# A change to a kernel

A Trainium2 kernel in Tile. Each change is traced through the code before it is run; then its result is given, and at the end why.

## The inputs

From the reference program:

~~~python
D_MODEL = 1024
BATCH = 1
SEQ = 256
DEPTH = 1
HEAD_DIM = 64
W_BR = D_MODEL // 2
N_BRANCH = 3
H_A = W_BR // HEAD_DIM
MOBA_BLOCK = 256
MOBA_TOPK = 3
MOBA_QCHUNK = 32
DIL_PAIRS = ((128, 1), (512, 4), (2048, 16))
N_DIL = len(DIL_PAIRS)
H_B = W_BR // HEAD_DIM
DIL_QCHUNK = 64
H_C = W_BR // HEAD_DIM
KV_C = 2
SWA_WINDOW = 128
N_BUCKETS = 32
REL_MAX_DIST = 2048
H_TOT = H_A + N_DIL * H_B + H_C
OFF_A = 0
OFF_B = H_A
OFF_C = H_A + N_DIL * H_B
EPS = 1e-6
NEG_INF = -1e30
SPLIT_SIZES = ([W_BR] * 4
               + [N_DIL * W_BR] * 3 + [W_BR]
               + [W_BR, KV_C * HEAD_DIM, KV_C * HEAD_DIM, W_BR]
               + [N_BRANCH * D_MODEL])
C_IN = int(sum(SPLIT_SIZES))
SPLIT_POINTS = [int(v) for v in np.cumsum(SPLIT_SIZES)[:-1]]
D_MIX = D_MODEL
ATTN_HEADS = (D_MIX // 2) // HEAD_DIM
ATTN_DIM = ATTN_HEADS * HEAD_DIM
CONV_DIM = D_MIX - ATTN_DIM
CONV_K = 3
IDX_HEADS = 8
IDX_DIM = 64
IDX_SCALE = (IDX_DIM ** -0.5) * (IDX_HEADS ** -0.5)
def setup_inputs(seed=0):
    out = dict(first_inputs(seed))
    for name, value in second_inputs(seed + 1).items():
        if name != "x":
            out[name + "_2"] = value
    return out
def setup_inputs(seed=0):
    import zlib
    import numpy as np
    out = dict(_drawn_inputs(seed))
    spreads = {}
    factors = {'ln_g': 3.984,
     'qk_g': 5.259,
     'sinks': 56.136,
     'norm1_g_2': 8.825,
     'q_norm_g_2': 64.0,
     'k_norm_g_2': 64.0,
     'kidx_norm_g_2': 48.888,
     'norm2_g_2': 8.0,
     'w_router_2': 3.931,
     'router_bias_2': 8.0,
     'w1_2': 3.971,
     'w3_2': 3.718,
     'w2_2': 3.7,
     'ws1_2': 3.541,
     'ws3_2': 3.36,
     'ws2_2': 3.353}
    for name, (base, spread) in spreads.items():
        noise = np.random.default_rng([zlib.crc32(name.encode()), seed]).standard_normal(out[name].shape)
        drawn = base * np.exp(spread * noise) if base else spread * noise
        out[name] = __import__('jax').numpy.asarray(drawn.astype(out[name].dtype))
    for name, factor in factors.items():
        out[name] = (out[name] * factor).astype(out[name].dtype)
    return out
~~~

## The kernel

This version passes the check below. Parts that the changes do not touch are left out, as marked.

~~~python
import math
from contextlib import ExitStack
import numpy as np
import concourse.bacc as bacc
import concourse.bass as bass
import concourse.tile as tile
from concourse import mybir
from concourse.bass_utils import run_bass_kernel_spmd
F32 = mybir.dt.float32
F32R = mybir.dt.float32r
I32 = mybir.dt.int32
AF = mybir.ActivationFunctionType
OP = mybir.AluOpType
AX = mybir.AxisListType
PSUM = bass.MemoryType.PSUM
DRAM = bass.MemoryType.DRAM
S = 256
D = 1024
KD = 8
NE = 64
# ... lines 21 to 27 left out
def layer1_columns():
# ... lines 29 to 31 left out
    def add(name, c, idx):
        names.append((name, c))
        cols.append(idx[256 * c:256 * c + 256])
# ... lines 35 to 44 left out
    for c in range(2):
        for g in range(3):
            add(f"qb{g}", c, QB + 512 * g + n(512))
            add(f"kb{g}", c, KB + 512 * g + n(512))
            add(f"vb{g}", c, VB + 512 * g + n(512))
        add("gb", c, GB + n(512))
    for m in range(4):
        for i in range(3):
# ... lines 53 to 59 stand in the diff
L2_WAIT, L2_IDX, L2_SEL, L2_GAP = 0, 2, 1, (0, 0)
L2_OFF = {"xc": 0, "bg": 512, "cg": 1024, "q": 1536, "k": 2048, "v": 2560, "qi": 3072}
def constants():
    c = {}
    j = np.arange(NREL)
    dist = 255 - j
    dc = np.maximum(dist, 0)
    lr = (np.log(np.maximum(dc, 1).astype(np.float32) / np.float32(16))
# ... lines 68 to 108 left out
for _n, _w in (("ln_g", 8), ("n1", 8), ("n2", 8), ("qkg", 6), ("qn", 1), ("kn", 1), ("kin", 1), ("conv", 12),
               ("c", 8), ("b_ada", 48), ("sink", 8), ("rb", 64), ("q16", 16), ("k16", 16), ("ki16", 16),
# ... lines 111 to 119 left out
def pack_inputs(i):
    i = {k: np.asarray(v) for k, v in i.items()}
    a = {}
    a["xT"] = pk(i["x"][0].T).reshape(128, KD * S)
# ... lines 124 to 132 left out
    a["w_in2"] = np.stack([pk(w2[:, L2_OFF[n] + 256 * c:L2_OFF[n] + 256 * c + 256]).reshape(128, -1)
                           for n, c in L2_NAMES])
# ... lines 135 to 137 left out
    def w13(w1, w3):
        e = w1.shape[0]
        z = np.concatenate([w1, w3], 2)
        return np.ascontiguousarray(z.reshape(e, KD, 128, 512).transpose(0, 2, 1, 3)).reshape(e, 128, -1)
# ... lines 142 to 152 left out
    vec = np.concatenate([
# ... lines 154 to 162 left out
    a["vec"] = np.ascontiguousarray(vec)
# ... lines 164 to 167 left out
class Build:
# ... lines 169 to 172 left out
    def rot(self, pool, shape, dt, tag, bufs):
        i = self.turn.get(tag, 0)
        self.turn[tag] = (i + 1) % bufs
        return pool.tile(shape, dt, tag=f"{tag}_{i}", name=tag, bufs=1)
    def debug(self, name, t, at=None):
# ... lines 178 to 180 left out
    def copy(self, out, in_):
        self.flip ^= 1
        if self.flip:
            self.nc.scalar.activation(out, in_, AF.Copy)
# ... lines 185 to 191 left out
    def fetch(self, src):
        n = src.shape[-1]
        raw = self.rot(self.wp, [128, 2048], F32, "raw", 3)[:, 0:n]
        self.last_load = self.nc.sync.dma_start(raw, src).ins
        return raw
    def split(self, raw):
        n = raw.shape[-1]
        hi = self.rot(self.wp, [128, 2048], F32R, "wh", 3)[:, 0:n]
        lo = self.rot(self.wp, [128, 2048], F32R, "wl", 3)[:, 0:n]
        with self.behind(self.hold):
            self.last_split = (self.nc.scalar.activation(hi, raw, AF.Copy).ins,
                               self.nc.vector.tensor_tensor(lo, raw, hi, OP.subtract).ins)
        return hi, lo
    def prime(self):
        a = self.a
        self.todo = ([a["w_in"][i] for i in range(len(L1_NAMES))] + [a["w_branch"][m] for m in range(8)]
                     + [a["w_out"][m] for m in range(4)] + [a["w_in2"][i] for i in range(len(L2_NAMES))]
# ... lines 209 to 212 left out
    def weight(self):
        if self.todo:
            self.ready.append(self.split(self.fetch(self.todo.pop(0))))
        return self.ready.pop(0)
    def rsqrt(self, src, n, mul, dst, e=None):
        nc = self.nc
        e = e or nc.vector
        v = self.tiny.tile([128, 16], F32, tag="rv", name="rv")[:, 0:n]
        y = self.tiny.tile([128, 16], F32, tag="ry", name="ry")[:, 0:n]
        t = self.tiny.tile([128, 16], F32, tag="rt", name="rt")[:, 0:n]
        e.tensor_scalar(v, src, mul, EPS, OP.mult, OP.add)
        e.tensor_scalar(y.bitcast(I32), v.bitcast(I32), -0.5, 0x5F3759DF, OP.mult, OP.add)
        if e is nc.vector:
            for it in range(3):
                o = dst if it == 2 else y
# ... lines 228 to 230 left out
        else:
            for it in range(3):
                o = dst if it == 2 else y
# ... lines 234 to 237 left out
    def pst(self, shape, tag):
        t = self.rot(self.ps, [128, 512], F32, tag, 2)
        n = int(np.prod(shape[1:]))
        v = t[0:shape[0], 0:n]
        if len(shape) == 3:
            v = v.rearrange("p (a b) -> p a b", a=shape[1])
        return v
# ... lines 245 to 247 left out
    def vec(self, n):
        lo, hi = VEC[n]
        return self.vecs[:, lo:hi]
    def small(self, shape, dt, tag, bufs=1):
        return self.mo.tile(shape, dt, tag=tag, name=tag, bufs=bufs)
    def s2(self, name, dt=F32, shape=(128, 2, S)):
        return self.s2p.tile(list(shape), dt, tag="s2", name=name)
    def wk(self, shape, tag, bufs, dt=F32):
        return self.rot(self.work, shape, dt, tag, bufs)
    def ss_add(self, ss, m):
        nc = self.nc
        sq = self.s2("sqx")
        nc.scalar.activation(sq, self.x[:, 2 * m:2 * m + 2, :], AF.Square)
        nc.vector.tensor_tensor(sq[:, 0, :], sq[:, 0, :], sq[:, 1, :], OP.add)
        for qt in range(2):
            nc.tensor.matmul(ss[:, qt, :], sq[:, 0, 128 * qt:128 * qt + 128], self.ones2, start=m == 0 and qt == 0,
                             stop=m == 3, skip_group_check=True)
    def ss_bc(self, ss):
        nc = self.nc
        r = self.tiny.tile([128, 4], F32, tag="rr", name="rr")
        self.rsqrt(ss.rearrange("p a b -> p (a b)"), 4, 1.0 / D, r)
        bc = self.pst([128, S], "O")
        for qt in range(2):
            nc.tensor.matmul(bc[:, 128 * qt:128 * qt + 128], r[:, 2 * qt:2 * qt + 1].to_broadcast([128, 128]),
                             self.vec("ident"))
        return bc
# ... lines 274 to 278 left out
    def proj_fm(self, wH, wL, xs, order=range(KD), slot=None, tag="mm"):
        ps = self.pst([128, 2, S], tag)
        for t in range(2):
            for n, k in enumerate(order):
                c = k * 256 + 128 * t
                xH, xL = xs(k)
                self.mm3(ps[:, t, :], wH[:, c:c + 128], wL[:, c:c + 128], xH, xL, n == 0, n == KD - 1)
# ... lines 286 to 288 left out
    def proj_tm(self, wH, wL, xs, slot=None):
        ps = self.pst([128, 2, S], "mm")
        for t in range(2):
            for k in range(KD):
                c = k * 256
                xH, xL = xs(k)
                ts = slice(128 * t, 128 * t + 128)
                self.mm3(ps[:, t, :], xH[:, ts], xL[:, ts], wH[:, c:c + 256], wL[:, c:c + 256], k == 0, k == KD - 1)
# ... lines 297 to 299 left out
    def proj_tm0(self, wH, wL, xs, slot):
        nc = self.nc
        ps = self.pst([128, 2, S], "mm")
        for part in range(2):
            for k in range(KD):
                w = slice(256 * k, 256 * k + 256)
                xH, xL = xs(k)
                for t in range(2):
                    ts = slice(128 * t, 128 * t + 128)
                    if part:
                        nc.tensor.matmul(ps[:, t, :], xH[:, ts], wL[:, w], start=False, stop=k == KD - 1,
                                         skip_group_check=True)
                    else:
                        nc.tensor.matmul(ps[:, t, :], xH[:, ts], wH[:, w], start=k == 0 and t == 0, stop=False,
                                         skip_group_check=True)
                        nc.tensor.matmul(ps[:, t, :], xL[:, ts], wH[:, w], start=False, stop=False,
                                         skip_group_check=True)
# ... lines 317 to 319 left out
    def head_norm(self, ps, nh, e=None):
        nc = self.nc
        sq = self.wk([128, 2 * S], "sq", 2)[:, 0:2 * nh * 64]
        nc.scalar.activation(sq.rearrange("p (t f) -> p t f", t=2), ps, AF.Square)
        ss = self.tiny.tile([128, 8], F32, tag="hss", name="hss")[:, 0:2 * nh]
        nc.vector.tensor_reduce(ss, sq.rearrange("p (h d) -> p h d", d=64), AX.X, OP.add)
        r = self.tiny.tile([128, 8], F32, tag="hr", name="hr")[:, 0:2 * nh]
        self.rsqrt(ss, 2 * nh, 1.0 / 64, r, e)
        return r
    def to_fm(self, src, nj):
        nc = self.nc
        tp = self.pst([128, nj, S], "T")
        for j in range(nj):
            for t in range(2):
                nc.tensor.transpose(tp[:, j, 128 * t:128 * t + 128], src[:, t, 128 * j:128 * j + 128],
                                    self.vec("ident"))
# ... lines 336 to 349 left out
    def later(self, d, f):
        self.agenda.setdefault(self.now + d, []).append(f)
    def attn(self, groups, load_tb, sinks, done):
# ... lines 353 to 356 left out
        st = {}
        def qk(g):
            q, k, v = groups[g]
            if g == 0:
                for half in range(2):
                    st["m", half] = self.tiny.tile([128, 2, 4], F32, tag="am", name="am", bufs=4)
                    st["s", half] = self.tiny.tile([128, 2, 4], F32, tag="as", name="as", bufs=4)
                    st["t", half] = self.tiny.tile([128, 4], F32, tag="at", name="at", bufs=4)
            tb = load_tb(g)
            ss = [self.pst([128, 384], "S") for half in range(2)]
            for half in range(2):
                nc.tensor.matmul(ss[half][:, 0:256], q[hs[half], 128:256], k[hs[half], 0:256])
            for half in range(2):
                nc.tensor.matmul(ss[half][:, 256:384], q[hs[half], 0:128], k[hs[half], 0:128])
            for half in range(2):
                m = st["m", half]
                sp = st["sp", half, g] = self.wk([128, 384], "sp", SP_BUFS)
                for qt, (lo, hi) in enumerate(parts):
# ... lines 375 to 380 left out
                    nc.vector.tensor_tensor_reduce(sp[:, lo:hi], ss[half][:, lo:hi], tb(half, qt), 1.0, init, OP.add,
# ... lines 382 to 388 left out
        def softmax(half):
            m, s, tot, sink = st["m", half], st["s", half], st["t", half], sinks[half]
            for g in range(G):
                for qt, (lo, hi) in enumerate(parts):
                    p = st["sp", half, g][:, lo:hi]
                    nc.scalar.activation(p, p, AF.Exp, bias=m[:, qt, G - 1:G], scale=-1.0,
                                         accum_out=s[:, qt, g:g + 1])
            if sink is not None:
                for qt in range(2):
                    nc.vector.tensor_tensor(tot[:, 2 + qt:3 + qt], m[:, qt, 0:1], sink, OP.subtract)
# ... lines 399 to 401 left out
            elif G > 1:
                nc.vector.tensor_reduce(tot[:, 0:2], s[:, :, 0:G], AX.X, OP.add)
# ... lines 404 to 406 left out
            for g in range(G):
                for qt, (lo, hi) in enumerate(parts):
                    p = st["sp", half, g]
                    nc.vector.tensor_scalar(p[:, lo:hi], p[:, lo:hi], tot[:, qt:qt + 1], None, OP.mult)
        def pt(g):
            for half in range(2):
                p = st["sp", half, g]
                t = self.pst([128, 384], "T")
                nc.tensor.transpose(t[:, 128:256], p[:, 0:128], self.vec("ident"))
                nc.tensor.transpose(t[:, 256:384], p[:, 128:256], self.vec("ident"))
                nc.tensor.transpose(t[:, 0:128], p[:, 256:384], self.vec("ident"))
                st["pt", half, g] = self.wk([128, 384], "pts", PTS_BUFS)
                self.copy(st["pt", half, g], t)
        def pv(g):
            v = groups[g][2]
            if g == 0:
                st["o"] = self.pst([128, S], "O")
            o = st["o"]
            for half in range(2):
                nc.tensor.matmul(o[hs[half], 0:256], v(half, 0), st["pt", half, g][:, 0:256], start=g == 0, stop=False,
                                 skip_group_check=True)
            for half in range(2):
                nc.tensor.matmul(o[hs[half], 128:256], v(half, 1), st["pt", half, g][:, 256:384], start=False,
                                 stop=g == G - 1, skip_group_check=True)
# ... lines 431 to 434 left out
    def run(self):
        tc, nc, a = self.tc, self.nc, self.a
        with ExitStack() as es:
            ent = es.enter_context
            self.const = ent(tc.tile_pool(name="const", bufs=1))
            self.tiny = ent(tc.tile_pool(name="tiny", bufs=3))
            self.mo = ent(tc.tile_pool(name="mo", bufs=1))
            self.wp = ent(tc.tile_pool(name="wp", bufs=3))
            self.ps = ent(tc.tile_pool(name="ps", bufs=2, space=PSUM))
            self.dram = ent(tc.tile_pool(name="dram", bufs=1, space=DRAM))
            self.vecs = self.const.tile([128, VECW], F32, tag="vecs", name="vecs")
            nc.sync.dma_start(self.vecs, a["vec"])
            self.x = self.const.tile([128, KD, S], F32, tag="x", name="x")
            xT = a["xT"].rearrange("p (a b) -> p a b", a=KD)
# ... lines 449 to 454 left out
            self.ada = self.const.tile([128, 48], F32, tag="ada", name="ada")
            with ExitStack() as es1:
                ent1 = es1.enter_context
                self.hp = ent1(tc.tile_pool(name="hp", bufs=1))
                self.work = ent1(tc.tile_pool(name="work", bufs=2))
                self.s2p = ent1(tc.tile_pool(name="s2p", bufs=S2_BUFS))
                self.hH = self.hp.tile([128, KD, S], F32R, tag="hH", name="hH")
                self.hL = self.hp.tile([128, KD, S], F32R, tag="hL", name="hL")
# ... lines 463 to 466 left out
            with tc.tile_pool(name="moe", bufs=1, reuse_waits="tile") as self.mp:
                self.moe()
    def xs(self, k):
        return self.hH[:, k, :], self.hL[:, k, :]
    def ada_piece(self):
# ... lines 472 to 476 left out
        raw = self.wk([128, KD, 128], "ada", 2)
        with self.tc.issue_after(self.last_load):
            nc.sync.dma_start(raw, self.a["w_ada"][m].rearrange("p (a b) -> p a b", a=KD))
        with self.behind(self.hold_ada):
            nc.gpsimd.tensor_tensor(raw, raw, self.silc.unsqueeze(2).to_broadcast([128, KD, 128]), OP.mult)
        for n in (4, 2, 1):
            nc.gpsimd.tensor_tensor(raw[:, 0:n, :], raw[:, 0:n, :], raw[:, n:2 * n, :], OP.add)
        def fin():
            ps = self.pst([128, 2], "T")
            nc.tensor.matmul(ps, raw[:, 0, :], self.ones2)
            nc.vector.tensor_tensor(self.ada[:, m:m + 1], ps[:, 0:1], self.vec("b_ada")[:, m:m + 1], OP.add)
        self.later(3, fin)
    def layer1(self):
        tc, nc, a = self.tc, self.nc, self.a
        x, hH, hL = self.x, self.hH, self.hL
        self.ada_n = 0
        rr = self.s2("rel_a", shape=(128, 512))
        re = self.s2("rel_b", shape=(128, 512))
        rm = self.s2("rel_c", shape=(128, 512))
# ... lines 496 to 500 left out
        ss = self.pst([128, 2, 2], "O")
        for m in range(4):
            self.ss_add(ss, m)
        bc = self.ss_bc(ss)
        for k in range(KD):
            hn = self.wk([128, S], "hn", 4)
            nc.vector.scalar_tensor_tensor(hn, x[:, k, :], self.vec("ln_g")[:, k:k + 1], bc, OP.mult, OP.mult)
            i0 = nc.scalar.activation(hH[:, k, :], hn, AF.Copy)
            i2 = i1 if k else None
            i1 = (nc.gpsimd if k % 2 == 0 else nc.vector).tensor_tensor(hL[:, k, :], hn, hH[:, k, :], OP.subtract)
# ... lines 511 to 513 left out
        th = self.small([128, 8], F32, "silt")
        nc.scalar.activation(th, self.vec("c"), AF.Tanh, scale=0.5)
        nc.vector.tensor_scalar(th, th, 0.5, 0.5, OP.mult, OP.add)
        nc.vector.tensor_tensor(self.silc, th, self.vec("c"), OP.mult)
        gq = self.small([128, 6], F32, "gq")
        nc.vector.tensor_scalar(gq, self.vec("qkg"), -0.125, None, OP.mult)
        nsink = self.small([128, 8], F32, "nsink")
        nc.vector.tensor_scalar(nsink, self.vec("sink"), -1.0, None, OP.mult)
        def tb_load(row, step):
            t = self.wk([128, 2, 256], "tb", 3)
# ... lines 524 to 526 left out
        T = {}
        br = {}
        GI = {"qa": 0, "ka": 1, "qb": 2, "kb": 3, "qc": 4}
        def qk_chunk(name, c, ps):
            isq = name[0] == "q"
            r = self.head_norm(ps, 4)
            qn = self.wk([128, 2, S], "qn", 2)
# ... lines 534 to 536 left out
            dst = T[name, c] = self.s2(name)
            def fin():
                tp = self.to_fm(qn, 2)
                gi = GI[name[:2]]
                if isq:
                    nc.scalar.activation(dst.rearrange("p j (t f) -> p (j t) f", t=2),
                                         tp.rearrange("p j (t f) -> p (j t) f", t=2)[:, :, ::-1], AF.Copy,
                                         scale=gq[:, gi:gi + 1])
                else:
                    nc.scalar.activation(dst, tp, AF.Copy, scale=self.vec("qkg")[:, gi:gi + 1])
            return fin
        def kvc_chunk(ps):
            kv = T["kvc"] = self.s2("kvc")
            self.copy(kv[:, 1, :].rearrange("p (t f) -> p t f", t=2), ps[:, :, 128:256])
            r = self.head_norm(ps[:, :, 0:128], 2)
            qn = self.wk([128, 2, S], "qn", 2)
# ... lines 553 to 556 left out
            def fin():
                tp = self.to_fm(qn, 1)
                nc.scalar.activation(kv[:, 0:1, :], tp, AF.Copy, scale=self.vec("qkg")[:, 5:6])
            return fin
        def chunk(name, c):
            wH, wL = self.weight()
            kind = name[:2]
            if kind in ("va", "vb"):
                ps = self.proj_tm(wH, wL, self.xs, self.slot)
                T[name, c] = self.s2(name)
                self.copy(T[name, c], ps)
            elif kind in ("qa", "ka", "qb", "kb", "qc"):
                proj = self.proj_tm0 if name == "qa" and c == 0 else self.proj_tm
                ps = proj(wH, wL, self.xs, self.slot)
                self.later(1, qk_chunk(name, c, ps))
            elif name == "kvc":
                ps = self.proj_tm(wH, wL, self.xs, self.slot)
                self.later(1, kvc_chunk(ps))
            elif name in ("ga", "gb", "gc"):
                ps = self.proj_fm(wH, wL, self.xs, slot=self.slot)
                t = self.wk([128, 2, S], "sq", 2)
                nc.scalar.activation(t, ps, AF.Tanh, scale=0.5)
                T[name, c] = self.s2(name)
                nc.vector.scalar_tensor_tensor(T[name, c], t, 1.0, ps, OP.add, OP.mult)
            else:
                ps = self.proj_fm(wH, wL, self.xs, slot=self.slot)
                T[name, c] = self.s2(name)
                nc.scalar.activation(T[name, c], ps, AF.Tanh, scale=0.5)
        def merge(i, j):
            def f(o):
                name, c = ("ga", "gb", "gc")[i], j // 2
                if (i, c) not in br:
                    br[i, c] = (self.s2("bH", F32R), self.s2("bL", F32R))
                bH, bL = br[i, c]
                t = self.wk([128, S], "hn", 4)
# ... lines 592 to 594 left out
                nc.scalar.activation(bH[:, j % 2, :], t, AF.Copy)
                nc.vector.tensor_tensor(bL[:, j % 2, :], t, bH[:, j % 2, :], OP.subtract)
# ... lines 597 to 618 left out
        for ci, (name, c) in enumerate(L1_NAMES):
            if ci == 2:
                with tc.issue_after(self.last_mm):
                    eps = self.pst([40, NREL], "T")
# ... lines 623 to 640 left out
        for m in range(8):
            wH, wL = self.weight()
            mg = self.wk([128, S], "hn", 4)
            for i in (0, 2, 1):
                ps = self.pst([128, S], ("mm", "T", "S")[i])
                for kk in range(4):
                    c = (4 * i + kk) * 128
                    bH, bL = br[i, kk // 2]
                    self.mm3(ps, wH[:, c:c + 128], wL[:, c:c + 128], bH[:, kk % 2, :], bL[:, kk % 2, :], kk == 0,
                             kk == 3)
                g = T[f"gate{i}", m // 2][:, m % 2, :]
                if i == 0:
                    nc.vector.scalar_tensor_tensor(mg, g, 1.0, ps, OP.add, OP.mult)
                else:
                    t = self.wk([128, S], "hn", 4)
                    nc.vector.scalar_tensor_tensor(t, g, 1.0, ps, OP.add, OP.mult)
                    nc.vector.tensor_tensor(mg, mg, t, OP.add)
# ... lines 658 to 663 stand in the diff
            for t in range(2):
# ... lines 665 to 670 stand in the diff
        pi = self.small([128, 2], I32, "rp_i")
        nc.gpsimd.dma_start(pi, self.a["pos"])
        pf = self.small([128, 2], F32, "rp_f")
        nc.vector.tensor_copy(pf, pi)
        ang = self.small([128, 2, 8], F32, "rp_a")
        for t in range(2):
            nc.vector.tensor_scalar(ang[:, t, :], self.cm("freq"), pf[:, t:t + 1], None, OP.mult)
        magic = 12582912.0
# ... lines 679 to 682 left out
        for dst, shift in ((Sn, 0.0), (C, 0.25)):
# ... lines 684 to 693 left out
            nc.scalar.activation(dst, r, AF.Sin)
        self.rope = {}
        for name in ("i", "q16", "k16", "ki16"):
            tc_ = self.small([128, 2, 16], F32, "rc" + name)
            ts_ = self.small([128, 2, 16], F32, "rs" + name)
            for half in range(2):
# ... lines 700 to 705 left out
                else:
                    g = self.vec(name).unsqueeze(1).to_broadcast([128, 2, 16])
# ... lines 708 to 711 left out
        for name in ("qn", "kn", "kin"):
            g = self.small([128, 1], F32, "rg" + name)
            nc.vector.tensor_scalar(g, self.vec(name), self.cm("nropem"), self.cm("ropem"), OP.mult, OP.add)
# ... lines 715 to 717 left out
    def rope_apply(self, qn, name, nh):
        nc = self.nc
        C, Sn = (z.unsqueeze(2).to_broadcast([128, 2, nh, 16]) for z in self.rope[name])
        sw = self.tiny.tile([128, 2, 4, 16], F32, tag="rsw", name="rsw", bufs=1)[:, :, 0:nh, :]
        for half in range(2):
            o = slice(8 * half, 8 * half + 8)
            w = slice(8 - 8 * half, 16 - 8 * half)
            nc.vector.tensor_tensor(sw[:, :, :, o], qn[:, :, :, w], Sn[:, :, :, o], OP.mult)
# ... lines 726 to 737 stand in the diff
            t = self.wk([128, S], "hn", 4)
            b = self.ada[:, ada0 + k:ada0 + k + 1]
            nc.vector.scalar_tensor_tensor(t, x[:, k, :], sc[:, k:k + 1], bc, OP.mult, OP.mult)
# ... lines 741 to 746 stand in the diff
        tc, nc, a = self.tc, self.nc, self.a
        x = self.x
        T = {}
        kw = self.s2("kiwi", shape=(128, 512))
# ... lines 751 to 757 stand in the diff
                w = (kw, kw2)[k // 4]
                nc.tensor.matmul(ps[:, t, :], h[k][:, 128 * t:128 * t + 128], w[:, 72 * (k % 4):72 * (k % 4) + 72],
                                 start=k == 0 and t == 0, stop=k == KD - 1, skip_group_check=True)
        wi = self.small([128, 2, 8], F32, "wi")
        nc.scalar.activation(wi, ps[:, :, 64:72], AF.Copy, scale=(64 ** -0.5) * (8 ** -0.5))
        r = self.head_norm(ps[:, :, 0:64], 1)
        kn = self.wk([128, 2, S], "qn", 2)[:, :, 0:128].rearrange("p t (u d) -> p t u d", d=64)
        nc.vector.tensor_tensor(kn, ps[:, :, 0:64].unsqueeze(2).to_broadcast([128, 2, 2, 64]),
                                r.unsqueeze(2).unsqueeze(3).to_broadcast([128, 2, 2, 64]), OP.mult)
        self.rope_apply(kn, "ki16", 2)
        ki = self.s2("ki")[:, 0, :]
        def fin_ki():
            tp = self.to_fm(kn.rearrange("p t u d -> p t (u d)"), 1)
            nc.scalar.activation(ki, tp[:, 0, :], AF.Copy, scale=self.rgain["kin"])
        self.later(1, fin_ki)
        mix = {}
        def mixed(k, src):
            c = k // 2
            if c not in mix:
                mix[c] = (self.s2("mH", F32R), self.s2("mL", F32R))
# ... lines 778 to 784 stand in the diff
                nc.vector.tensor_tensor(u, ps, cv["xc"], OP.mult)
                o = self.s2("cvo")
                cw = self.vec("conv")
                for t in range(2):
                    j = 2 * c + t
                    nc.vector.tensor_scalar(o[:, t, :], u[:, t, :], cw[:, 8 + j:9 + j], None, OP.mult)
                    nc.vector.scalar_tensor_tensor(o[:, t, 1:S], u[:, t, 0:S - 1], cw[:, 4 + j:5 + j], o[:, t, 1:S],
                                                   OP.mult, OP.add)
                    nc.vector.scalar_tensor_tensor(o[:, t, 2:S], u[:, t, 0:S - 2], cw[:, j:j + 1], o[:, t, 2:S],
                                                   OP.mult, OP.add)
                    nc.vector.tensor_tensor(o[:, t, :], o[:, t, :], cv["bg"][:, t, :], OP.mult)
                    mixed(j, o[:, t, :])
            return f
        def chunk(name, c):
            wH, wL = self.weight()
            if name in ("q", "k", "v", "qi"):
                proj = self.proj_tm0 if name == "qi" and c == 0 else self.proj_tm
                ps = proj(wH, wL, self.xs, self.slot)
                dst = T[name, c] = self.s2(name)
                if name == "v":
                    self.copy(dst, ps)
                    return
                qn = self.wk([128, 2, S], "qn", 2)
                if name == "qi":
# ... lines 809 to 811 left out
                else:
                    nc.scalar.activation(qn, ps, AF.Copy)
# ... lines 814 to 819 left out
                def fin():
                    nc.scalar.activation(dst, self.to_fm(qn, 2), AF.Copy, scale=gain)
                self.later(L2_LAG[name], fin)
                return
            ps = self.proj_fm(wH, wL, self.xs, slot=self.slot)
            if name == "cg":
                conv(c)(ps)
                return
            cv[name] = self.s2(name)
            self.copy(cv[name], ps)
        sm = self.s2("score", shape=(128, 512)), self.s2("mask", shape=(128, 512))
        score, mask = (z[:, 0:384] for z in sm)
        def index_head(hd):
            j, half = hd // 2, hd % 2
            hs = slice(64 * half, 64 * half + 64)
            q = T["qi", j // 2][:, j % 2, :]
            ps = self.pst([128, 384], "S")
            nc.tensor.matmul(ps[:, 0:256], q[hs, 128:256], ki[hs, :])
            nc.tensor.matmul(ps[:, 256:384], q[hs, 0:128], ki[hs, 0:128])
            rl = self.wk([128, 384], "sp", SP_BUFS)
# ... lines 840 to 847 left out
        def select(n):
            if n == 0:
                nc.vector.tensor_tensor(score, score, self.cm("causal"), OP.subtract)
                self.debug("score", score)
            m8 = self.tiny.tile([128, 8], F32, tag="m8", name="m8")
# ... lines 853 to 855 left out
                nc.vector.match_replace(score[:, lo:hi], m8, score[:, lo:hi], -3.0e38)
            if n == 3:
                nc.vector.tensor_scalar(mask, score, -2.0e38, BIG, OP.is_gt, OP.mult)
                nc.vector.tensor_tensor(mask, mask, self.cm("causal"), OP.max)
        def heads(j):
            c, jj = j // 2, j % 2
            vs = lambda half: slice(128 * jj + 64 * half, 128 * jj + 64 * half + 64)
            mtb = lambda half, qt: mask[:, 0:256] if qt == 0 else mask[:, 256:384]
# ... lines 864 to 870 stand in the diff
                self.units += [lambda hd=hd: [index_head(hd + i) for i in range(L2_IDX)] for hd in range(0, 8, L2_IDX)]
                self.units += [lambda n=n: [select(n + i) for i in range(L2_SEL)] for n in range(0, 4, L2_SEL)]
            have.add((name, c))
            if name in "qkv" and all((z, c) in have for z in "qkv"):
                self.units += [lambda: None] * L2_GAP[c]
                for j in (2 * c, 2 * c + 1):
# ... lines 877 to 882 stand in the diff
            ps = self.proj_fm(wH, wL, mx, order=(4, 5, 6, 7, 0, 1, 2, 3), tag=("mm", "S")[m % 2])
            for t in range(2):
                k = 2 * m + t
# ... lines 886 to 899 stand in the diff
        for k in range(KD):
            for qt in range(2):
                nc.tensor.matmul(ps[:, qt, :], h2[k][:, 128 * qt:128 * qt + 128], wr[:, NE * k:NE * k + NE],
                                 start=k == 0 and qt == 0, stop=k == KD - 1, skip_group_check=True)
        rt = [self.s2("r"), self.s2("r"), self.s2("r", shape=(128, 512))]
        free = [r[:, t, s:s + 128].rearrange("p (a b) -> p a b", a=2) for r in rt[:2] for t in range(2) for s in (0, 128)]
        w = lambda n: free.pop()
        lg, sa, sb, sel, G = w("r_lg"), w("r_sa"), w("r_sb"), w("r_sel"), w("r_G")
        nc.vector.tensor_copy(lg, ps)
        nc.scalar.activation(sa, ps, AF.Tanh, scale=0.5)
        nc.vector.tensor_scalar(sa, sa, 0.5, 0.5, OP.mult, OP.add)
        nc.vector.tensor_scalar(sb, ps, -87.0, None, OP.max)
        nc.scalar.activation(sb, sb, AF.Exp, scale=-1.0)
# ... lines 913 to 917 left out
        rb = self.vec("rb").unsqueeze(1).to_broadcast([128, 2, NE])
        nc.vector.tensor_tensor(sb, sa, rb, OP.add)
        m8 = self.tiny.tile([128, 2, 8], F32, tag="rm8", name="rm8")
# ... lines 921 to 926 left out
        cps = self.pst([64, 4], "S")
# ... lines 928 to 931 left out
        rk = self.pst([128, 2, NE], "S")
# ... lines 933 to 937 left out
        sb_ps = self.pst([128, NE], "S")
# ... lines 939 to 942 left out
        gps = self.pst([64, S], "S")
        for qt in range(2):
            nc.tensor.transpose(gps[:, 128 * qt:128 * qt + 128], sg[:, qt, :], self.vec("ident"))
        self.sgT = self.small([64, S], F32R, "sgT")
        nc.scalar.activation(self.sgT, gps, AF.Copy)
# ... lines 948 to 952 left out
        pps = self.pst([64, 4], "S")
        nc.tensor.matmul(pps[:, 0:2], lt[0:64, 0:64], nb[:, 2:4])
        st = self.small([64, 4], F32, "st")
        nc.vector.tensor_copy(st[:, 0:2], pps[:, 0:2])
        nc.vector.tensor_tensor(st[:, 2:3], st[:, 1:2], cnt[:, 0:1], OP.add)
        nc.vector.tensor_scalar(st[:, 3:4], st[:, 0:1], 1.0, None, OP.add)
        self.st = st
        io = self.cm("iota")[0:64, 0:NB]
        e1, e2 = rt[2][0:64, 0:NB], rt[2][0:64, 128:128 + NB]
        nc.vector.tensor_scalar(e1, io, st[:, 0:1], nb[:, 0:1], OP.is_equal, OP.mult)
        nc.vector.tensor_scalar(e2, io, st[:, 3:4], nb[:, 1:2], OP.is_equal, OP.mult)
        p2 = self.small([64, 4], F32, "p2")
        nc.vector.tensor_copy(p2[:, 0:1], self.cm("pcol")[0:64, :])
        nc.vector.tensor_copy(p2[:, 2:3], st[:, 1:2])
        nc.vector.tensor_scalar(p2[:, 3:4], st[:, 1:2], 128.0, None, OP.add)
        lps = self.pst([1, 2, NB], "S")
# ... lines 969 to 974 left out
        nps = self.pst([1, 2], "S")
# ... lines 976 to 979 left out
        den = self.tiny.tile([128, 2], F32, tag="rden", name="rden")
        nc.vector.tensor_reduce(den, G, AX.X, OP.add)
# ... lines 982 to 988 left out
        nc.vector.tensor_tensor(self.mtL[:, :, 0:NE], G, self.mtH[:, :, 0:NE], OP.subtract)
# ... lines 990 to 999 left out
        self.tmH = self.rot(self.wp, [128, 2048], F32R, "wh", 3).rearrange("p (t d) -> p t d", t=2)
        self.tmL = self.rot(self.wp, [128, 2048], F32R, "wl", 3).rearrange("p (t d) -> p t d", t=2)
        for qt in range(2):
            for kk in range(2):
                tp = self.pst([128, 512], "T")
                for k in range(4):
                    nc.tensor.transpose(tp[:, 128 * k:128 * k + 128], h2[4 * kk + k][:, 128 * qt:128 * qt + 128],
                                        self.vec("ident"))
# ... lines 1008 to 1036 stand in the diff
            for t in range(2):
                d = 2 * m + t
                for f in range(2):
                    c = 1024 * f + 128 * d
                    self.mm3(ps[:, t, :], wH[:, c:c + 128], wL[:, c:c + 128], hH[:, f, :], hL[:, f, :], f == 0, f == 1)
            for t in range(2):
                d = 2 * m + t
                nc.vector.scalar_tensor_tensor(self.x[:, d, :], ps[:, t, :], self.ada[:, 40 + d:41 + d],
                                               self.x[:, d, :], OP.mult, OP.add)
    def moe(self):
        tc, nc, a, mp = self.tc, self.nc, self.a, self.mp
        st = self.st
        iota = self.cm("iota")
        def tile(shape, dt, tag, bufs=1):
            return mp.tile(shape, dt, tag=tag, name=tag, bufs=bufs)
        XT = tile([128, KD, NSLOT + 128], F32, "XT")
# ... lines 1053 to 1055 left out
        rawt = lambda: self.rot(self.wp, [128, 2048], F32, "raw", 3)
# ... lines 1057 to 1073 left out
        for c in range(4):
            cs = slice(512 * c, 512 * c + 512)
            se = tile([64, 2], F32, "se", 2)
            nc.vector.tensor_scalar(se, st[:, 1:3], -512.0 * c, None, OP.add)
# ... lines 1078 to 1083 left out
            for t in range(2):
                R = self.pst([128, 512], "O")
# ... lines 1086 to 1088 left out
                P.append(p)
            for k in range(KD + 1):
                dst = self.pst([128, 512], dst_tags[k % 4])
                for t in range(2):
                    if k < KD:
                        lH, lL = self.tmH[:, t, 128 * k:128 * k + 128], self.tmL[:, t, 128 * k:128 * k + 128]
                        o = dst
                    else:
                        lH, lL, o = self.mtH[:, t, :], self.mtL[:, t, :], dst[0:66]
                    nc.tensor.matmul(o, lH, P[t], start=t == 0, stop=False)
                    nc.tensor.matmul(o, lL, P[t], start=False, stop=t == 1)
                if k == KD:
                    nc.vector.tensor_tensor(ME[:, cs], dst[0:66], E, OP.mult)
                elif k % 2:
                    nc.vector.tensor_copy(XT[:, k, cs], dst)
                else:
                    nc.scalar.activation(XT[:, k, cs], dst, AF.Copy)
# ... lines 1106 to 1109 left out
        xH = [tile([128, 4, 128], F32R, f"xH{h}") for h in range(2)]
        xL = [tile([128, 4, 128], F32R, f"xL{h}") for h in range(2)]
# ... lines 1112 to 1116 left out
        th = tile([128, S], F32, "th")
# ... lines 1118 to 1120 left out
        acc2 = [self.pst([128, 512], t) for t in ("S", "S", "T", "T")]
        acc = [acc2[d // 2][:, S * (d % 2):S * (d % 2) + S] for d in range(KD)]
        pa = self.pst([128, 512], "mm")
        py = [self.pst([128, 512], "mm"), self.pst([128, 512], "O")]
        pm = self.pst([128, 512], "O")
        half = lambda p: slice(1024 * p, 1024 * p + 1024)
        def split_wh(h, p):
            nc.scalar.activation(WH[h][:, half(p)], rw[h][:, half(p)], AF.Copy)
        def split_wl(h, p):
            nc.vector.tensor_tensor(WL[h][:, half(p)], rw[h][:, half(p)], WH[h][:, half(p)], OP.subtract)
        def split_vh(f):
            nc.scalar.activation(VH[f], rw2[f], AF.Copy)
        def split_vl(f):
            nc.gpsimd.tensor_tensor(VL[f], rw2[f], VH[f], OP.subtract)
        def xsrc(h, s):
            return XT[:, 4 * h:4 * h + 4, bass.ds(s, 128)]
        def split_xh(h, s):
            nc.vector.tensor_scalar(xH[h], xsrc(h, s), 1.0, None, OP.mult)
        def split_xl(h, s):
            nc.vector.tensor_tensor(xL[h], xsrc(h, s), xH[h], OP.subtract)
        def stage_a(h, part):
            for k in range(4):
                ws = slice(512 * k, 512 * k + 512)
                if part == 0:
                    nc.tensor.matmul(pa, xH[h][:, k, :], WH[h][:, ws], start=h == 0 and k == 0, stop=False)
                    nc.tensor.matmul(pa, xL[h][:, k, :], WH[h][:, ws], start=False, stop=False)
                else:
                    nc.tensor.matmul(pa, xH[h][:, k, :], WL[h][:, ws], start=False, stop=h == 1 and k == 3)
        def tanh():
            nc.scalar.activation(th, pa[:, 0:256], AF.Tanh, scale=0.5)
        def hidden1():
            nc.vector.scalar_tensor_tensor(th, th, 1.0, pa[:, 0:256], OP.add, OP.mult)
        def hidden2():
            nc.vector.scalar_tensor_tensor(ht, th, meta[:, 0:1], pa[:, 256:512], OP.mult, OP.mult)
        tsrc = py[1][:, 0:256].rearrange("p (a b) -> p a b", a=2)
        def stage_t():
            for f in range(2):
                nc.tensor.transpose(py[1][:, 128 * f:128 * f + 128], ht[:, 128 * f:128 * f + 128], self.vec("ident"))
        def split_th():
            nc.scalar.activation(tH, tsrc, AF.Copy)
        def split_tl():
            nc.vector.tensor_tensor(tL, tsrc, tH, OP.subtract)
# ... lines 1163 to 1169 left out
        def split_yh(h):
            nc.scalar.activation(yH[h], py[h], AF.Copy)
        def split_yl(h):
            nc.vector.tensor_tensor(yL[h], py[h], yH[h], OP.subtract)
        def stage_c(h):
            for d in range(4 * h, 4 * h + 4):
                ds = slice(128 * (d % 4), 128 * (d % 4) + 128)
                nc.tensor.matmul(acc[d], yH[h][:, ds], Q, start=False, stop=False, skip_group_check=True)
                nc.tensor.matmul(acc[d], yL[h][:, ds], Q, start=False, stop=True, skip_group_check=True)
# ... lines 1179 to 1190 left out
        for d2 in range(4):
            nc.tensor.matmul(acc2[d2], zr[:, 0:128], zr, start=True, stop=False, skip_group_check=True)
        for f in range(2):
            for h in range(2):
                hs = slice(512 * h, 512 * h + 512)
                nc.scalar.activation(VH[f][:, hs], z, AF.Copy)
                nc.scalar.activation(VL[f][:, hs], z, AF.Copy)
# ... lines 1198 to 1271 left out
        for d in range(KD):
            o = tile([128, S], F32, "o", 4)
            nc.vector.scalar_tensor_tensor(o, acc[d], self.ada[:, 40 + d:41 + d], self.x[:, d, :], OP.mult, OP.add)
            nc.sync.dma_start(self.out[:, S * d:S * d + S], o)
def build(nc, packed, dbg_shapes=None):
    aps = {k: nc.dram_tensor(k, v.shape, mybir.dt.from_np(v.dtype), kind="ExternalInput").ap()
           for k, v in packed.items()}
    out = nc.dram_tensor("out", (128, KD * S), F32, kind="ExternalOutput").ap()
# ... lines 1280 to 1282 left out
def kernel(**inputs):
# ... lines 1284 to 1287 left out
    o = np.asarray(r.results[0]["out"]).reshape(128, KD, S).transpose(2, 1, 0).reshape(1, S, D)
    return np.ascontiguousarray(o)
~~~

## The check

Each version is built for the chip and then run in the instruction-level simulator with its race detector on. The run must end, and the outputs must be finite and agree with the reference within bounds. A version can fail by a data race, a semaphore race, a deadlock, NaN or inf, wrong values, a read of memory that it has not written, or a refusal by the build. The simulator fills memory that was never written with NaN and refuses most reads of bytes that still belong to an earlier tile. Tile gives a tile its slot at its first write; tiles of one tag take their slots in the order in which the code first writes them, while other ready work may be reordered; a deadlock over slots is found when the kernel is built.

## Change 1, to the kernel above

~~~diff
--- before.py
+++ after.py
@@ -53,7 +53,7 @@
             add(f"gate{i}", m, GT + 1024 * i + n(1024))
     return names, cols, perm_c
 L1_NAMES, L1_COLS, PERM_C = layer1_columns()
-L2_NAMES = [("qi", 0), ("qi", 1), ("xc", 0), ("bg", 0), ("q", 0), ("k", 0), ("v", 0), ("cg", 0), ("q", 1), ("k", 1),
+L2_NAMES = [("xc", 0), ("bg", 0), ("qi", 0), ("qi", 1), ("q", 0), ("k", 0), ("cg", 0), ("v", 0), ("q", 1), ("k", 1),
             ("v", 1), ("xc", 1), ("bg", 1), ("cg", 1)]
 ATTN_SM, ATTN_PT, ATTN_STEP, ATTN_PV, ATTN_PACE, PTS_BUFS = 1, 2, 2, 1, 1, 3
 L2_LAG = {"qi": 2, "q": 2, "k": 2}
@@ -658,6 +658,7 @@
             nc.scalar.activation(hH[:, m, :], mg, AF.Copy)
             nc.vector.tensor_tensor(hL[:, m, :], mg, hH[:, m, :], OP.subtract)
         self.ss1 = self.pst([128, 2, 2], "O")
+        self.raw_start(self.vec("n1"), 0)
         for m in range(4):
             wH, wL = self.weight()
             ps = self.proj_fm(wH, wL, self.xs, tag=("mm", "S")[m % 2])
@@ -665,6 +666,7 @@
                 k = 2 * m + t
                 nc.vector.scalar_tensor_tensor(x[:, k, :], ps[:, t, :], 0.25, x[:, k, :], OP.mult, OP.add)
             self.ss_add(self.ss1, m)
+            self.raw_split(m)
         self.debug("x1", x.rearrange("p a b -> p (a b)"))
     def rope_tables(self):
         nc = self.nc
@@ -726,12 +728,47 @@
         q16 = qn[:, :, :, 0:16]
         nc.vector.tensor_tensor(q16, q16, C, OP.mult)
         nc.vector.tensor_tensor(q16, q16, sw, OP.add)
-    def norm_mod(self, ss, g, ada0):
+    def raw_start(self, g, ada0):
         nc = self.nc
+        st = self.raw = {"ada0": ada0}
+        sc = st["sc"] = self.tiny.tile([128, 8], F32, tag="nsc", name="nsc")
+        nc.vector.scalar_tensor_tensor(sc, self.ada[:, ada0 + 8:ada0 + 16], 1.0, g, OP.add, OP.mult)
+        b = self.ada[:, ada0:ada0 + 8]
+        b2 = st["b2"] = self.tiny.tile([128, 8, 2], F32R, tag="nb2", name="nb2", bufs=1)
+        nc.vector.tensor_copy(b2[:, :, 0], b)
+        nc.vector.tensor_tensor(b2[:, :, 1], b, b2[:, :, 0], OP.subtract)
+        st["H"], st["L"] = [], []
+    def raw_split(self, m):
+        nc, st, x = self.nc, self.raw, self.x
+        st["H"].append(self.s2("xsH", F32R, (128, 2, S + 2)))
+        if m % 2 == 0:
+            st["L"].append(self.wk([128, 4, S], "ada", 2, F32R))
+        H = st["H"][m]
+        nc.vector.tensor_copy(H[:, :, S:S + 2], st["b2"][:, 2 * m:2 * m + 2, :])
+        for t in range(2):
+            k = 2 * m + t
+            nc.scalar.activation(H[:, t, 0:S], x[:, k, :], AF.Copy, scale=st["sc"][:, k:k + 1])
+            i = nc.vector.scalar_tensor_tensor(st["L"][k // 4][:, k % 4, :], x[:, k, :], st["sc"][:, k:k + 1], H[:, t, 0:S],
+                                               OP.mult, OP.subtract)
+        return i
+    def raw_mm(self, ps, k, wH, wL):
+        nc, st = self.nc, self.raw
+        H, L = st["H"][k // 2][:, k % 2, :], st["L"][k // 4][:, k % 4, :]
+        nc.tensor.matmul(ps, wH, H, start=k == 0, stop=False)
+        nc.tensor.matmul(ps, wL, H, start=False, stop=False)
+        nc.tensor.matmul(ps[:, 0:S], wH, L, start=False, stop=k == KD - 1)
+    def raw_end(self, ps, dst, tag):
+        nc, st = self.nc, self.raw
+        b = self.tiny.tile([128, 1], F32, tag="rb" + tag, name="rb", bufs=1)
+        nc.vector.tensor_reduce(b, ps[:, S:S + 2], AX.X, OP.add)
+        nc.vector.tensor_tensor(dst, ps[:, 0:S], st["bc"], OP.mult)
+        return b
+    def norm_mod(self, ss):
+        nc, st = self.nc, self.raw
         x, hH, hL = self.x, self.hH, self.hL
-        sc = self.tiny.tile([128, 8], F32, tag="nsc", name="nsc")
-        nc.vector.scalar_tensor_tensor(sc, self.ada[:, ada0 + 8:ada0 + 16], 1.0, g, OP.add, OP.mult)
+        ada0, sc = st["ada0"], st["sc"]
         bc = self.ss_bc(ss)
+        st["bc"] = self.wk([128, S], "sq", 2)
         hf = [self.s2("hf") for k in range(4)]
         h = [hf[k // 2][:, k % 2, :] for k in range(KD)]
         for k in range(KD):
@@ -741,6 +778,8 @@
             i0 = nc.scalar.activation(hH[:, k, :], t, AF.Identity, bias=b)
             nc.gpsimd.tensor_scalar(h[k], t, b, None, OP.add)
             i1 = nc.vector.scalar_tensor_tensor(hL[:, k, :], t, b, hH[:, k, :], OP.add, OP.subtract)
+            if k == 1:
+                nc.scalar.activation(st["bc"], bc, AF.Copy)
         self.hold = (i0.ins, i1.ins)
         return h
     def layer2(self):
@@ -751,7 +790,20 @@
         kw2 = self.s2("kiwi2", shape=(128, 512))
         nc.sync.dma_start(kw[:, 0:288], a["w_kiwi"][:, 0:288])
         nc.sync.dma_start(kw2[:, 0:288], a["w_kiwi"][:, 288:576])
-        h = self.norm_mod(self.ss1, self.vec("n1"), 0)
+        w = [self.weight(), self.weight()]
+        raw = [[self.pst([128, S + 2], tag) for t in range(2)] for tag in ("mm", "S")]
+        for k in range(KD):
+            for i in range(2):
+                for t in range(2):
+                    c = 256 * k + 128 * t
+                    self.raw_mm(raw[i][t], k, w[i][0][:, c:c + 128], w[i][1][:, c:c + 128])
+        h = self.norm_mod(self.ss1)
+        cv = {}
+        for i, n in enumerate(("xc", "bg")):
+            cv[n] = self.s2(n)
+            for t in range(2):
+                b = self.raw_end(raw[i][t], cv[n][:, t, :], f"{i}{t}")
+                nc.scalar.activation(cv[n][:, t, :], cv[n][:, t, :], AF.Identity, bias=b)
         ps = self.pst([128, 2, 72], "T")
         for k in range(KD):
             for t in range(2):
@@ -778,7 +830,6 @@
             H, L = mix[c][0][:, k % 2, :], mix[c][1][:, k % 2, :]
             nc.scalar.activation(H, src, AF.Copy)
             nc.vector.tensor_tensor(L, src, H, OP.subtract)
-        cv = {}
         def conv(c):
             def f(ps):
                 u = self.s2("cvu")
@@ -864,7 +915,7 @@
             self.attn([(T["q", c][:, jj, :], T["k", c][:, jj, :], lambda half, t: T["v", c][:, t, vs(half)])],
                       lambda g: mtb, (None, None), lambda o: mixed(4 + j, o))
         have = set()
-        for name, c in L2_NAMES:
+        for name, c in L2_NAMES[2:]:
             chunk(name, c)
             if (name, c) == ("qi", 1):
                 self.units += [lambda: None] * L2_WAIT
@@ -877,6 +928,7 @@
                     heads(j)
         self.drain()
         ss2 = self.pst([128, 2, 2], "O")
+        self.raw_start(self.vec("n2"), 24)
         mx = lambda k: (mix[k // 2][0][:, k % 2, :], mix[k // 2][1][:, k % 2, :])
         for m in range(4):
             wH, wL = self.weight()
@@ -886,14 +938,16 @@
                 nc.vector.scalar_tensor_tensor(x[:, k, :], ps[:, t, :], self.ada[:, 16 + k:17 + k], x[:, k, :],
                                                OP.mult, OP.add)
             self.ss_add(ss2, m)
+            self.raw_split(m)
         self.debug("x2", x.rearrange("p a b -> p (a b)"))
         wr = self.s2("wr", shape=(128, KD * NE))
         nc.sync.dma_start(wr, a["w_router"])
-        h2 = self.norm_mod(ss2, self.vec("n2"), 24)
+        ab = self.shared_a()
+        h2 = self.norm_mod(ss2)
         for k in range(KD):
             self.debug("h2", h2[k], slice(S * k, S * k + S))
         self.router(h2, wr)
-        self.shared()
+        self.shared_b(ab)
     def router(self, h2, wr):
         nc, a = self.nc, self.a
         ps = self.pst([128, 2, NE], "S")
@@ -1008,29 +1062,30 @@
                 hs = slice(512 * kk, 512 * kk + 512)
                 nc.scalar.activation(self.tmH[:, qt, hs], tp, AF.Copy)
                 nc.vector.tensor_tensor(self.tmL[:, qt, hs], tp, self.tmH[:, qt, hs], OP.subtract)
-    def shared(self):
-        nc, a = self.nc, self.a
+    def shared_a(self):
         w = [self.weight(), self.weight()]
-        ab = [self.pst([128, 2, S], "mm") for t in range(2)]
+        ab = [[self.pst([128, S + 2], tag) for t in range(2)] for tag in ("mm", "S")]
         for k in range(KD):
-            xH, xL = self.xs(k)
             wH, wL = w[k // 4]
-            for t in range(2):
-                for g in range(2):
+            for g in range(2):
+                for t in range(2):
                     c = 512 * (k % 4) + 256 * g + 128 * t
-                    p = ab[t][:, g, :]
-                    nc.tensor.matmul(p, wH[:, c:c + 128], xH, start=k == 0 and g == 0, stop=False,
-                                     skip_group_check=True)
-                    nc.tensor.matmul(p, wH[:, c:c + 128], xL, start=False, stop=False, skip_group_check=True)
-                    nc.tensor.matmul(p, wL[:, c:c + 128], xH, start=False, stop=k == KD - 1, skip_group_check=True)
+                    self.raw_mm(ab[g][t], k, wH[:, c:c + 128], wL[:, c:c + 128])
+        return ab
+    def shared_b(self, ab):
+        nc = self.nc
         hH, hL = self.s2("shH", F32R), self.s2("shL", F32R)
+        u = [self.s2("sha") for g in range(2)]
         for t in range(2):
+            b = [self.raw_end(ab[g][t], u[g][:, t, :], f"{g}{t}") for g in range(2)]
+            ua, ub = u[0][:, t, :], u[1][:, t, :]
             th = self.wk([128, S], "hn", 4)
-            nc.scalar.activation(th, ab[t][:, 0, :], AF.Tanh, scale=0.5)
-            nc.vector.scalar_tensor_tensor(th, th, 1.0, ab[t][:, 0, :], OP.add, OP.mult)
-            nc.vector.scalar_tensor_tensor(th, th, 0.5, ab[t][:, 1, :], OP.mult, OP.mult)
-            nc.scalar.activation(hH[:, t, :], th, AF.Copy)
-            nc.vector.tensor_tensor(hL[:, t, :], th, hH[:, t, :], OP.subtract)
+            nc.scalar.activation(ua, ua, AF.Identity, bias=b[0])
+            nc.scalar.activation(th, ua, AF.Tanh, scale=0.5)
+            nc.vector.scalar_tensor_tensor(th, th, 1.0, ua, OP.add, OP.mult)
+            nc.vector.scalar_tensor_tensor(th, ub, b[1], th, OP.add, OP.mult)
+            nc.scalar.activation(hH[:, t, :], th, AF.Copy, scale=0.5)
+            nc.vector.scalar_tensor_tensor(hL[:, t, :], th, 0.5, hH[:, t, :], OP.mult, OP.subtract)
         wH, wL = self.weight()
         for m in range(4):
             ps = self.pst([128, 2, S], "mm")
~~~

### Trace

1. The diff, in order.
 - `L2_NAMES`: `xc0`, `bg0` move to the front; `cg0` goes before `v0`.
 - Layer 1 tail: `raw_start` for n1, and `raw_split(m)` after each `ss_add`.
 - `raw_start`: tiny tiles `nsc` and `nb2`. `raw_split`: four `xsH` tiles (tag `s2`, 258 columns) and two L tiles (tag `ada`).
 - `raw_mm`, `raw_end`: PSUM tiles of 258 columns, tiny tags `rb00` to `rb11`.
 - `norm_mod`: a copy of `bc` into a work tile of tag `sq`.
 - `layer2`: two raw projections in `mm` and `S` before `norm_mod`, then `cv`; the loop runs over `L2_NAMES[2:]`.
 - Second norm: `raw_start` with n2, `raw_split`, `shared_a` before `norm_mod`, `shared_b` after `router`.
 - `shared_a` and `shared_b`: four PSUM tiles held across `router`; `u` is two `s2` tiles.

2. Weight order. `pack_inputs` stacks `w_in2` from `L2_NAMES`, and `prime` queues `w_in2[i]` in the same order. The two `self.weight()` calls at the top of `layer2` therefore get `xc0` and `bg0`, and the loop starts at `qi0`. `conv(0)` reads `cv["xc"]` and `cv["bg"]`, filled before the loop. Order agrees.

3. The arithmetic of the raw path. `H[:, t, 0:S]` is the rounded x·sc and L is the remainder. Columns 256 and 257 hold the high and low parts of b. For each k, wH and wL multiply all 258 columns and wH multiplies L. `raw_end` adds the two bias columns into `b` and multiplies the first 256 columns by `bc`. The result is bc·Wᵀ(sc·x) + Wᵀb, the projection of the modulated norm. In `shared_b`, `th` becomes (tanh(ua/2)+1)·ua, then (ub + b[1])·th, and the factor 0.5 is applied at both `hH` and `hL`. This matches the removed code.

4. PSUM in `raw_mm`. One tile is 258 × 4 = 1032 bytes, inside a 2048-byte bank, and each of the four tiles has its own bank. The Trainium skill's PSUM page says the first matmul of a group clears the bank's bits; `start=k == 0` covers all 258 columns, and later matmuls add. The final matmul (k=7) sets stop on only 0:256. That page states that `last_mm` has no observable effect in hardware, so the values of columns 256 and 257 stand. How the group check views this is not printed.

5. Does the `ada` tag alias something live? `ada_piece` uses a 128 × 8 × 128 tile, 4096 bytes per partition; L is 4 × 256 × 4 = 4096 bytes. m=0 takes one slot and m=2 the other. m=1 and m=3 reuse `st["L"][k // 4]` for k = 2,3 and 6,7, so all eight k are written before `raw_mm`. A slot still owned by an ada piece is waited for by Tile. When columns 0 to 15 and 24 to 39 of `ada` are filled lies in left-out lines.

6. Layer 2's use of PSUM. `raw` holds `mm_0`, `mm_1`, `S_0` and `S_1`. Until `raw_end`, `norm_mod` takes only an `O` tile through `ss_bc`. The kiwi projection takes `T` and comes after `raw_end`. The readers of the four tiles need `st["bc"]` and `cv` tiles. Those `s2` tiles follow `hf`, which need only `x`, `sc`, `bc` and `ada`. Nothing ahead of `raw_end` asks for `mm` or `S`, so this first site releases its banks.

7. The second site: the same four banks, but `router` in between. The code order is `ab = self.shared_a()`, `norm_mod(ss2)`, `self.router(h2, wr)`, `self.shared_b(ab)`. `ab` is built from `for tag in ("mm", "S")` with two tiles each. `pst` rotates over two tags of `bufs=1`, so both `S_0` and `S_1` belong to `ab[1][0]` and `ab[1][1]`.
 `router` begins with `ps = self.pst([128, 2, NE], "S")`. Whichever parity the turn has, its bank belongs to one of the `ab[1]` tiles. The first router matmul (k=0, qt=0) therefore cannot take its slot before that tile's last reader.

8. Who is that last reader? Only `raw_end(ab[g][t], u[g][:, t, :], ...)` in `shared_b` reads the tile: a `tensor_reduce` into `b`, and `nc.vector.tensor_tensor(dst, ps[:, 0:S], st["bc"], OP.mult)` into `u`. Question: can Tile move these ahead of the router matmul? By data alone yes: `ab`, `st["bc"]` and the tiny `rb` tile depend on nothing in `router`. So holding the bank over `router` in code order does not by itself close a cycle.

9. The slot of `u` decides it. `u = [self.s2("sha") for g in range(2)]`, and `s2` gives every tile the single tag `s2` irrespective of name. `router` also makes `rt = [self.s2("r"), self.s2("r"), self.s2("r", shape=(128, 512))]`. Tiles of one tag are first written in the order in which the code writes them.
 The first `rt` write is visible: `free` lists four views and `pop` takes the last, a piece of `rt[1]`, for `lg`. It is written by `nc.vector.tensor_copy(lg, ps)`, which reads the router `ps`. So the first writes of `u[0]` and `u[1]` must come after this copy.

10. The chain, for a router `ps` on the bank of `ab[1][t]`:
 - the router matmul into `ps` waits for the release of `ab[1][t]`;
 - the release waits for the `tensor_tensor` that writes `u[1]`;
 - the first write of `u[1]` comes after the first write of `rt[1]` in tag `s2`;
 - that write, `tensor_copy(lg, ps)`, waits for the router matmul.
 With t=0, the `raw_end` writing `u[1][:, 0, :]` is itself the first write of `u[1]`. With t=1, the `raw_end` comes after it on the same tile. Either parity closes the circle, and the number of `s2` slots does not open it.

11. Did the old code have this? The removed `shared()` allocated only `mm` tiles after `router`, when every `S` tile's readers preceded it in code. The circle comes from the `S` pair crossing `router`.

12. Remaining places. `tmH` and `tmL` take `wh`/`wl` slots after the shared weights; the readers of the first two weights are the `shared_a` matmuls, issued before `router`. The `s2` slot grows by 16 bytes to 2064 before padding; `S2_BUFS` is left out, so no total is formed. `rb` tiles are read soon after being written.

13. Weighing. The values and the layer 2 site hold up. The slot circle between `S` and `s2` is independent of timing and is found while scheduling the build, before any instruction runs. The forecast is a deadlock at build; the remaining doubt is whether the order within tag `s2` is enforced as strictly as stated when free slots remain.

Verdict before the run: it deadlocks (chance of passing: 9 in 100).

### Result

The version deadlocked.

~~~text
DeadlockException: Deadlock detected!
Tile S_7313 (needed by I-7314, InstMatmult from kernel.py::956) is waiting for a slot of tag 'S_0' of pool 'ps' (bufs=1); all of that tag's slots are held by S_7151.
If the tiles on a line above must be live at the same time, raise bufs= for their tag or give some of them another tag.
  line 1341, in kernel: build(nc, packed)
  line 1336, in build: with tile.TileContext(nc) as tc:
~~~

## Trying a fix

Steps 7 to 10 found it: `S_7313` is the router's first `ps`, `I-7314` at line 956 its matmul, and `S_7151` the `ab[1]` tile holding `S_0`. The `raw_end` calls and the first writes of `u` can precede `router` and its `rt` tiles in code; `norm_mod` has supplied `bc` by then.

~~~diff
--- before.py
+++ after.py
@@ -945,8 +945,10 @@
         ab = self.shared_a()
         h2 = self.norm_mod(ss2)
+        u = [self.s2("sha") for g in range(2)]
+        bs = [[self.raw_end(ab[g][t], u[g][:, t, :], f"{g}{t}") for g in range(2)] for t in range(2)]
         for k in range(KD):
             self.debug("h2", h2[k], slice(S * k, S * k + S))
         self.router(h2, wr)
-        self.shared_b(ab)
+        self.shared_b(u, bs)
     def router(self, h2, wr):
         nc, a = self.nc, self.a
@@ -1073,10 +1075,9 @@
                     self.raw_mm(ab[g][t], k, wH[:, c:c + 128], wL[:, c:c + 128])
         return ab
-    def shared_b(self, ab):
+    def shared_b(self, u, bs):
         nc = self.nc
         hH, hL = self.s2("shH", F32R), self.s2("shL", F32R)
-        u = [self.s2("sha") for g in range(2)]
         for t in range(2):
-            b = [self.raw_end(ab[g][t], u[g][:, t, :], f"{g}{t}") for g in range(2)]
+            b = bs[t]
             ua, ub = u[0][:, t, :], u[1][:, t, :]
             th = self.wk([128, S], "hn", 4)
~~~

All four banks are now read out before `router` asks for `S`, and `u` is first written before `rt`, so no edge leads back. Two `u` tiles cross `router`: with `wr`, four `hf` and three `rt` that is ten `s2` tiles, against 24 for `br` and the gates in layer 1. The four `rb` tags have a slot each. The doubt left is a hidden fault, such as the group stop that covers only columns 0:256, or a space total. Chance of passing: 77 in 100.

The patched version passed the check.

The run confirms that the circle is gone and that no second fault stops the check; the patched version was not run on a chip. The patch cures the fault for the check and keeps the raw projections ahead of `norm_mod`. It gives up little: two `u` tiles and the four `rb` values now stay live across `router`. Moving `u` and moving its writers were tested together, not each alone.

## Why change 1 failed

The rule that decides the case is the stated slot order: tiles of one tag are first written in code order, even where other ready work may be reordered. It binds `u` to the router's `rt` tiles because `s2` gives both one tag, though no data passes between them. The message shows just the wait for the bank. Before the change nothing was exposed to this, since no `S` tile taken before `router` had a reader left in or after it.

On a chip. The build stops while the instructions are being ordered, so no program exists and nothing reaches a chip.

The trace in hindsight. Steps 7 to 10 decided it. One count is false: step 9 says that `free` lists four views, but two tiles, two values of `t` and two of `s` give eight; the last one popped is still a piece of `rt[1]`, so the chain stands. The bytes recount: 258 × 4 = 1032 for a raw tile, 4 × 256 × 4 = 4096 for L, and 2 × 258 × 4 = 2064 for `xsH`. The doubt in step 13, whether order within tag `s2` binds with slots free, is answered by the stated rule, which has no exception for free slots. The deadlock and the repair agree with it: without that order the `raw_end` calls depend on nothing in `router`, as step 8 says. Steps 4, 5 and 12 left open the group check, the filling of `ada` and the space total; the patched version keeps those lines and passes.

To carry over. When a PSUM tile is held across a call that reuses its tag, check that its last reader can run before the call needs that slot, including whether the reader's output tile shares a tag with tiles that the call writes earlier in code but can write only after it has the slot.
